# A change to a kernel

A Trainium2 kernel in Tile for eight cores. Each change is traced through the code before it is run; then its result is given, and at the end why.

## The inputs

From the reference program:

~~~python
D_MODEL = 1024
BATCH = 1
SEQ = 1024
DEPTH = 1
HEAD_DIM = 64
DIFF_HEADS = 4
DIFF_WIDTH = DIFF_HEADS * 2 * HEAD_DIM
NSA_HEADS = 8
NSA_KV_HEADS = 2
NSA_GROUP = NSA_HEADS // NSA_KV_HEADS
NSA_WIDTH = NSA_HEADS * HEAD_DIM
NSA_KV_WIDTH = NSA_KV_HEADS * HEAD_DIM
CMP_BLOCK = 32
CMP_STRIDE = 16
CMP_HIDDEN = 128
SEL_BLOCK = 64
SEL_TOPN = 16
WINDOW = 512
N_GATES = 3 * NSA_HEADS
Q_BLOCK = 128
SEL_Q_BLOCK = 32
MIX_WIDTH = DIFF_WIDTH + NSA_WIDTH
D_FF = -(-8 * D_MODEL // (3 * 256)) * 256
N_ALIBI = DIFF_HEADS + NSA_HEADS
LN_EPS = 1e-5
RMS_EPS = 1e-5
NEG_INF = -1e30
DEEPNORM_ALPHA = (2.0 * DEPTH) ** 0.25
DEEPNORM_BETA = (8.0 * DEPTH) ** -0.25
OFF_DQ = 0
OFF_DK = OFF_DQ + DIFF_WIDTH
OFF_DV = OFF_DK + DIFF_WIDTH
OFF_NQ = OFF_DV + DIFF_WIDTH
OFF_CK = OFF_NQ + NSA_WIDTH
OFF_CV = OFF_CK + NSA_KV_WIDTH
OFF_SK = OFF_CV + NSA_KV_WIDTH
OFF_SV = OFF_SK + NSA_KV_WIDTH
OFF_WK = OFF_SV + NSA_KV_WIDTH
OFF_WV = OFF_WK + NSA_KV_WIDTH
N_IN = OFF_G + N_GATES
~~~

The reference program's inputs, by name, type and shape, before any split over the cores:

~~~text
x: bfloat16 [1, 1024, 1024]
w_in: bfloat16 [1, 1024, 2840]
diff_lq1: bfloat16 [1, 64]
diff_lk1: bfloat16 [1, 64]
diff_lq2: bfloat16 [1, 64]
diff_lk2: bfloat16 [1, 64]
diff_subln_g: bfloat16 [1, 128]
cmp_pe_k: bfloat16 [1, 32, 64]
cmp_w1_k: bfloat16 [1, 2048, 128]
cmp_w2_k: bfloat16 [1, 128, 64]
cmp_pe_v: bfloat16 [1, 32, 64]
cmp_w1_v: bfloat16 [1, 2048, 128]
cmp_w2_v: bfloat16 [1, 128, 64]
w_out: bfloat16 [1, 1024, 1024]
ln1_g: bfloat16 [1, 1024]
ln1_b: bfloat16 [1, 1024]
w_gate: bfloat16 [1, 1024, 2816]
w_up: bfloat16 [1, 1024, 2816]
w_down: bfloat16 [1, 2816, 1024]
ln2_g: bfloat16 [1, 1024]
ln2_b: bfloat16 [1, 1024]
~~~

## The kernel

This version passes the check below. Parts that the changes do not touch are left out, as marked.

~~~python
import contextlib
import numpy as np
import ml_dtypes
import concourse.bass as bass
from concourse import mybir
from concourse.replica_groups import get_cc_xor_peer_info
F32 = mybir.dt.float32
BF = mybir.dt.bfloat16
ACT = mybir.ActivationFunctionType
ALU = mybir.AluOpType
GROUPS = [list(range(8))]
ALPHA = 2.0 ** 0.25
NEG = float(np.float32(ml_dtypes.bfloat16(-1e30)))
# ... lines 14 to 17 left out
    return {}
def _split3(a):
    a = a.astype(np.float64)
    out = []
    for _ in range(3):
        t = a.astype(ml_dtypes.bfloat16)
        out.append(t)
        a = a - t.astype(np.float64)
# ... lines 26 to 37 stand in the diff
    tri_c = np.where(f <= p, NEG, 0.0)
    eye = np.eye(128)
    cm = np.concatenate([eye, tri_a, tri_c], 1).astype(ml_dtypes.bfloat16)
    mc = np.where((16 * n + 31)[None, :] <= pos[:, None], 0.0, NEG)
    mc = mc.reshape(8, 128, 63).transpose(1, 0, 2).reshape(128, 504)
    ah = float(ml_dtypes.bfloat16(ALPHA))
    cm2 = np.concatenate([eye * ah, eye * (ALPHA - ah), mc], 1).astype(ml_dtypes.bfloat16)
    n = np.arange(64)
    mcT = np.where((16 * n + 31 + (n == 63) * 9999)[:, None] <= pos[None, :], 0.0, -1e30).astype(ml_dtypes.bfloat16)
    return aux, cm, cm2, mcT
def kernel(tc, ins, outs):
    nc = tc.nc
    out = outs[0]
    PE, V, S, G, SP = nc.tensor, nc.vector, nc.scalar, nc.gpsimd, nc.sync
    aux_np, cm_np, cm2_np, mcT_np = _tables()
    aux_d = nc.inline_tensor(aux_np, name="tab_aux")
# ... lines 54 to 57 left out
    pid = nc.sync.partition_id()
    pid_v = nc.vector.partition_id()
    pid_g = nc.gpsimd.partition_id()
    with contextlib.ExitStack() as es:
        cst = es.enter_context(tc.sbuf_pool(name="cst", bufs=1))
        p1s = contextlib.ExitStack()
        wk = p1s.enter_context(tc.sbuf_pool(name="a1", bufs=1))
        psA = contextlib.ExitStack()
        ps = psA.enter_context(tc.psum_pool(name="ps", bufs=1))
        phase = [0]
        def big():
            if phase[0]:
                return ps.tile([128, 512], F32, name="s", tag="s", bufs=4)
            return ps.tile([128, 1024], F32, name="big", tag="big", bufs=3)
        def sm(shape, dt=F32, tag="o"):
            return ps.tile(shape, dt, name=tag, tag=tag, bufs=1)
        def after(a, b, cls=mybir.DependencyClass.NoSync):
            tc.add_manual_dep(a.ins, b.ins.name, mybir.DependencyInfo(cls, mybir.DependencyReason.DATA), reason="queue order")
            return a
        chunks = [(c, min(512, DFF - c)) for c in range(0, DFF, 512)]
        wgu = [cst.tile([128, 2, 8, 512], BF, name="wgu%d" % i, tag="wgu%d" % i) for i in range(4)]
        w_o = cst.tile([128, 8, 1024], BF, name="w_o")
        cm = cst.tile([128, 384], BF, name="cm")
        ident, triA, triC = [cm[:, 128 * k:128 * k + 128] for k in range(3)]
# ... lines 82 to 89 left out
        lncf = cst.tile([128, 2, 8], F32, name="lncf")
        mhalf = cst.tile([128, 8], F32, name="mhalf")
        snd_d = cst.tile([128, 8, 128], BF, name="snd_d")
        rcv_d = cst.tile([128, 8, 128], BF, name="rcv_d")
        snd_n = cst.tile([128, 8, 64], BF, name="snd_n")
        rcv_n = cst.tile([128, 8, 64], BF, name="rcv_n")
        xT = wk.tile([128, 8, 1024], BF, name="xT", tag="xT", bufs=1)
        wA = wk.tile([128, 8, 128], BF, name="wA")
        wB = wk.tile([128, 8, 128], BF, name="wB")
        wV = wk.tile([128, 8, 164], BF, name="wV")
        xs = [wk.tile([128, 4608], BF, name="x_sb", tag="PT%d" % b, bufs=1)[:, 0:4096].rearrange("p (b d) -> p b d", b=4) for b in range(2)]
        ksnd = wk.tile([128, 1024], BF, name="ksnd", tag="ksnd", bufs=1)[0:64, :]
# ... lines 102 to 104 left out
        qD, kD = [wk.tile([128, 1024], BF, name=n) for n in ("qD", "kD")]
        dvx = wk.tile([128, 8, 129], BF, name="dvx")
        w1 = wk.tile([128, 2, 16, 128], BF, name="w1")
# ... lines 108 to 111 left out
        mcT = wk.tile([128, 1024], BF, name="mcT")
        qC, qS, qW, kS, kW = [wk.tile([128, 1024], BF, name=n) for n in ("qC", "qS", "qW", "kS", "kW")]
# ... lines 114 to 116 left out
        xr = x[0, :, :].rearrange("(b p) d -> p b d", p=128)
        def ldx(b):
            SP.dma_start(out=xs[b // 4][:, b % 4:b % 4 + 2, :], in_=xr[:, b:b + 2, :])
        def ldw(dst, off, n):
            SP.dma_start(out=dst, in_=w_in[0, :, bass.ds(off, n)].rearrange("(k p) c -> p k c", p=128))
        grp, r, hd = pid // 4, pid % 4, pid // 2
        SP.dma_start(out=cm[:], in_=cm_d[:, :])
        ldx(0)
# ... lines 125 to 133 stand in the diff
        S.activation(dsq[:, 0:1], dsq[:, 3:4], ACT.Exp)
        dyn = wk.tile([128, 16], BF, name="dyn")
        V.memset(dyn[:], 0.0)
        V.tensor_copy(dyn[:, 8:9], dyn[:, bass.ds((pid_v // 4) * 4, 1)])
# ... lines 138 to 151 stand in the diff
        hh = wk.tile([128, 2, 128], BF, name="hh")
        kcT = wk.tile([128, 128], BF, name="kcT")
        vc = wk.tile([128, 65], BF, name="vc")
        mC = wk.tile([128, 8, 128], BF, name="mC")
        G.memset(mC[:], 0.0)
        G.memset(hh[:], 0.0)
        G.memset(kcT[:], 0.0)
        G.memset(kcT[64:65, 0:63], 1.0)
        G.memset(vc[:, 64:65], 0.0)
        G.memset(vc[0:64, 64:65], 1.0)
        G.memset(mhalf[:], -0.5)
        epsc = cst.tile([128, 1], F32, name="epsc")
        G.memset(epsc[:], 1e-5)
# ... lines 165 to 172 stand in the diff
        def ldcmp(k, nm):
            SP.dma_start(out=w2[:, 64 * k:64 * k + 64], in_=ins["cmp_w2_" + nm][0, :, :])
            SP.dma_start(out=pe[16 * k:16 * k + 16, :], in_=ins["cmp_pe_" + nm][0, :, :].rearrange("(c a) d -> c (a d)", a=2))
        ldcmp(0, "k")
        ldcmp(1, "v")
        SP.dma_start(out=cm2[:], in_=cm2_d[:, :])
        SP.dma_start(out=mcT[0:64, :], in_=mcT_d[:, :])
        SP.dma_start(out=xo[:], in_=x[0, bass.ds(pid * 128, 128), :])
        for k, nm in enumerate(("diff_lq1", "diff_lk1", "diff_lq2", "diff_lk2")):
            SP.dma_start(out=lqs[:, k, :], in_=ins[nm][0:1, :].to_broadcast([128, 64]))
        SP.dma_start(out=lnc[:, 0, :], in_=ins["ln1_g"][0, :].rearrange("(k p) -> p k", p=128))
        SP.dma_start(out=lnc[:, 1, :], in_=ins["ln1_b"][0, :].rearrange("(k p) -> p k", p=128))
        SP.dma_start(out=subg[:], in_=ins["diff_subln_g"][0, :].rearrange("(p a) -> p a", a=1))
        wor = ins["w_out"][0, :, :].rearrange("(k p) c -> p k c", p=128)
        wr = [ins[nm][0, :, :].rearrange("(k p) c -> p k c", p=128) for nm in ("w_gate", "w_up")]
        def gu(ci):
            c, n = chunks[ci]
            return [(wgu[ci][:, a, k:k + 4, 0:n], wr[a][:, k:k + 4, c:c + n]) for k in (0, 4) for a in range(2)]
        def first(ap):
            return ap[0:1, 0, 0:1]
        pieces = [(w1[:, k, :, :], ins["cmp_w1_" + nm][0, :, :].rearrange("(c p) h -> p c h", p=128)) for k, nm in enumerate(("k", "v"))]
        pieces += [(w_o[:, k:k + 2, :], wor[:, k:k + 2, :]) for k in range(0, 8, 2)]
        for ci in range(4):
            pieces += gu(ci)
# ... lines 197 to 217 stand in the diff
                for k in range(8):
                    PE.matmul(pt[:, b - b0, :], lhsT=xT[:, k, b * 128:(b + 1) * 128], rhs=wV[:, k, 0:163], start=(k == 0), stop=(k == 7))
            m = b1 - b0
            V.tensor_copy(vsnd[:, b0:b1, :], pt[:, 0:m, 128:160])
            V.tensor_copy(dvx[:, b0:b1, 0:128], pt[:, 0:m, 0:128])
            V.tensor_copy(gt[:, b0:b1, :], pt[:, 0:m, 160:163])
        def keep(ap, pattern, cm, op):
            pin(G.affine_select(out=ap, in_=ap, pattern=pattern, compare_op=op, fill=0.0, base=0, channel_multiplier=cm))
        lastp = [None]
        def pin(op):
            if lastp[0] is not None:
                after(op, lastp[0])
            lastp[0] = op
            return op
        def ring():
            Task.nring += 1
            b = (Task.nring - 1) % 6 * 1024
            return PTN[:, b:b + 1024]
        class Task:
            cnt = nring = 0
# ... lines 238 to 243 stand in the diff
            def p1(s):
                i, n = s.i, s.n
# ... lines 246 to 258 stand in the diff
            def pm(s):
                mp = sm([128, 128], tag="mp")
                i = s.i
                PE.matmul(mp[:], lhsT=s.mz[:], rhs=ident, start=True, stop=True)
# ... lines 263 to 280 stand in the diff
            def pv(s, o, vx, dv):
                for j in range(s.lo, s.i + 1):
                    a = (j - s.lo) * 128
                    PE.matmul(o, lhsT=s.PT[:, a:a + 128], rhs=vx[:, j, 0:dv + 1], start=(j == s.lo), stop=(j == s.i))
        class Pair:
            def __init__(s, qT, kT, win):
                s.qT, s.kT = qT, kT
                s.t = [Task(qT, kT, i, win, None) for i in (0, 1)]
            def p1(s):
                sp = big()
                for i, o in ((1, 0), (0, 256)):
# ... lines 292 to 302 stand in the diff
            def pm(s):
                mp = sm([128, 256], tag="mp")
                for i in range(2):
                    PE.matmul(mp[:, i * 128:(i + 1) * 128], lhsT=s.t[i].mz[:], rhs=ident, start=True, stop=True)
                S.copy(s.qT[64:65, 0:256], mp[64:65, :])
# ... lines 308 to 332 stand in the diff
        PTN = wk.tile([128, 6144], BF, name="PTN", tag="xT", bufs=1)
        D, off = [], 0
        for i in range(8):
            D.append(Task(qD, kD, i, False, PTD[:, off:off + (i + 1) * 128]))
            off += (i + 1) * 128
        seq = list(D)
        for i in range(7, 1, -1):
            seq += [Task(qS, kS, i, False, None), Task(qW, kW, i, True, None)]
        seq += [Pair(qS, kS, False), Pair(qW, kW, True)]
        st = {}
        gv = (pid_v // 4) * 4
        gvg = (pid_g // 4) * 4
        def share(dst, k, cut=0, E=V, g=gv):
            E.tensor_copy(dst, kall[:, bass.ds(g + k, 1), cut:1024].rearrange("p a t -> p (a t)"))
# ... lines 347 to 349 left out
        def pvD(i):
            o = sm([128, 2, 129])
            for a in range(2):
                D[i + a].pv(o[:, a, :], dvx, 128)
            rr = rl[:, i:i + 2, 0:1]
            V.reciprocal(rr, o[:, :, 128:129])
            for a in range(2):
                S.activation(snd_d[:, i + a, :], o[:, a, 0:128], ACT.Identity, scale=rl[:, i + a, 0:1])
        def pvN(i0):
            o = sm([128, 2, 2, 65]) if i0 else big()[:, 0:260].rearrange("p (a b c) -> p a b c", a=2, b=2)
            for a in (1, 0):
                i = i0 + a
                L, W = (seq[22 - 2 * i], seq[23 - 2 * i]) if i > 1 else (seq[20].t[i], seq[21].t[i])
                L.pv(o[:, a, 0, :], svx, 64)
                W.pv(o[:, a, 1, :], wvx, 64)
            rr = rl[:, i0:i0 + 2, 1:3]
            rec = V.reciprocal(rr, o[:, :, :, 64])
            if i0 == 0:
                after(rec, st["odn_i"])
            V.tensor_tensor(out=rr, in0=rr, in1=gt[:, i0:i0 + 2, 1:3], op=ALU.mult)
            if i0 > 2:
                V.tensor_tensor(out=accN[:, i0:i0 + 2], in0=o[:, :, :, 0:64], in1=rr.rearrange("p a (b c) -> p a b c", c=1).to_broadcast([128, 2, 2, 64]), op=ALU.mult)
                V.tensor_tensor(out=accN[:, i0:i0 + 2, 0, :], in0=accN[:, i0:i0 + 2, 0, :], in1=accN[:, i0:i0 + 2, 1, :], op=ALU.add)
                return
            for b in range(2):
                for a in (1, 0):
                    st["snd"] = V.scalar_tensor_tensor(out=(accN[:, i0 + a, 0, :], snd_n[:, i0 + a, :])[b], in0=o[:, a, b, 0:64], scalar=rl[:, i0 + a, 1 + b:2 + b],
                                                       in1=(acc[:, i0 + a, :], accN[:, i0 + a, 0, :])[b], op0=ALU.mult, op1=ALU.add)
        def cmp_1():
            peT = wk.tile([128, 32], BF, name="peT")
            ptp = sm([128, 32], BF)
# ... lines 381 to 398 stand in the diff
            V.tensor_tensor(out=h2[:], in0=hx[:], in1=hx[:], op=ALU.mult)
            V.tensor_scalar(h2[:], h2[:], 0.044715, 1.0, op0=ALU.mult, op1=ALU.add)
            V.tensor_tensor(out=h2[:], in0=h2[:], in1=hx[:], op=ALU.mult)
            st["hx"], st["h2"] = hx, h2
        def cmp_3():
            S.activation(st["h2"][:], st["h2"][:], ACT.Tanh, scale=float(np.sqrt(2.0 / np.pi)))
        def cmp_4():
            hx, h2 = st["hx"], st["h2"]
            V.tensor_scalar(h2[:], h2[:], 1.0, 0.5, op0=ALU.add, op1=ALU.mult)
            V.tensor_tensor(out=hh[:, :, 0:63], in0=h2[:], in1=hx[:], op=ALU.mult)
        def cmp_5():
            kp = sm([128, 2, 64])
            PE.matmul(kp[:, 0, 0:63], lhsT=w2[:], rhs=hh[:, 0, 0:63], start=True, stop=True)
            PE.matmul(kp[:, 1, :], lhsT=hh[:, 1, :], rhs=w2[:, 64:128], start=True, stop=True)
            V.tensor_copy(kcT[0:64, 0:63], kp[0:64, 0, 0:63])
            V.tensor_copy(vc[:, 0:64], kp[:, 1, :])
        def cmp_6():
# ... lines 416 to 422 stand in the diff
            PTc = wk.tile([128, 1024], BF, name="PTc")
            V.memset(PTc[:, 0:31], 0.0)
            st["PTc"] = PTc
            for i in range(8):
                PE.matmul(mp[:, i * 128:(i + 1) * 128], lhsT=mC[:, i, :], rhs=ident, start=True, stop=True)
            S.copy(qC[64:65, 0:512], mp[64:65, 0:512])
            V.tensor_copy(qC[64:65, 512:1024], mp[64:65, 512:1024])
        def cmp_8():
# ... lines 431 to 438 stand in the diff
            o = big()[:, 0:260].rearrange("p (a c) -> p a c", a=4)
            for a in range(4):
                PE.matmul(o[:, a, :], lhsT=PTc[:, (i0 + a) * 128:(i0 + a + 1) * 128], rhs=vc[:], start=True, stop=True)
            rr = rl[:, i0:i0 + 4, 3:4]
            V.tensor_scalar(rr, o[:, :, 64:65], 1e-30, None, op0=ALU.max)
            V.reciprocal(rr, rr)
            V.tensor_tensor(out=rr, in0=rr, in1=gt[:, i0:i0 + 4, 0:1], op=ALU.mult)
            V.tensor_tensor(out=acc[:, i0:i0 + 4, :], in0=o[:, :, 0:64], in1=rr.to_broadcast([128, 4, 64]), op=ALU.mult)
        oT = cst.tile([128, 8, 128], BF, name="oT")
        def lamf():
            lscr = wk.tile([128, 64], F32, name="lscr")
            for k in range(2):
                V.scalar_tensor_tensor(out=lscr[:], in0=lqs[:, 2 * k, :], scalar=1.0, in1=lqs[:, 2 * k + 1, :], op0=ALU.mult, op1=ALU.mult, accum_out=lam[:, k:k + 1])
            S.activation(lam[:, 0:2], lam[:, 0:2], ACT.Exp)
            V.tensor_tensor(out=lam[:, 2:3], in0=lam[:, 1:2], in1=lam[:, 0:1], op=ALU.subtract)
            V.tensor_scalar(lam[:, 3:4], lam[:, 2:3], -0.2, None, op0=ALU.add)
            V.tensor_scalar(subgf[:], subg[:], 0.8, None, op0=ALU.mult)
            V.tensor_copy(lncf[:], lnc[:])
        def rms_steps():
            od = wk.tile([128, 4, 128], F32, name="od")
            rd = rcv_d[:].rearrange("p (h c) e -> p h c e", c=2)
            pin(G.tensor_tensor(out=od[:], in0=rd[:, :, 1, :], in1=lam[:, 3:4].rearrange("p (h a) -> p h a", a=1).to_broadcast([128, 4, 128]), op=ALU.mult))
            yield
            pin(G.tensor_tensor(out=od[:], in0=od[:], in1=rd[:, :, 0, :], op=ALU.add))
# ... lines 463 to 484 left out
        def rms_b():
            odn = st["odn"]
            tp = big().bitcast(BF)[:, 0:512].rearrange("p (h t) -> p h t", h=4)
            for h in range(4):
                PE.transpose(tp[:, h, :], odn[:, h, :], ident)
            S.activation(oT[:, 0:4, :], tp, ACT.Identity, scale=subgf[:])
        ccs = contextlib.ExitStack()
        cc = ccs.enter_context(tc.collective(replica_groups=GROUPS, shared_outs=[kall[:], vall[:], rcv_d[:], rcv_n[:]], sems=4))
        i1 = cc.remote_dma_broadcast_einops(kall[:], ksnd, remote_sem=cc.sems[0], repeat="R p f -> S p R f")
        cc.wait_inc(cc.sems[0], i1, acquire=[kall[:]])
        def exchange():
            for k in range(2):
                share(ck2[0:64, k, :], k, 0, G, gvg)
                share(ck2[64:128, k, 0:1023], k, 1, G, gvg)
            i2 = cc.remote_dma_broadcast_einops(vall[:].rearrange("p r b c -> p r (b c)"), vsnd[:].rearrange("p b c -> p (b c)"), remote_sem=cc.sems[1], repeat="R p f -> S p R f")
            cc.wait_inc(cc.sems[1], i2, acquire=[vall[:]])
        def ext_k():
            share(kS[0:64, :], 2)
            share(kW[0:64, :], 3)
        def ext_v():
            for dst, k in ((svx, 0), (wvx, 2)):
                V.tensor_copy(dst[:, :, 0:64].rearrange("p b (a c) -> p b a c", a=2), vall[:, bass.ds(gv + k, 2), :, :].rearrange("p a b c -> p b a c"))
        def a2a(dst, src, k):
            st["inc%d" % k] = cc.remote_dma_broadcast_einops(dst[:], src[:], remote_sem=cc.sems[k], rearrange="R P S F -> S P R F")
        def a2a_w(dst, k):
            cc.wait_inc(cc.sems[k], st["inc%d" % k], acquire=[dst[:]])
        def gates():
            S.activation(gt[:], gt[:], ACT.Exp, scale=-1.0)
            V.tensor_scalar(gt[:], gt[:], 1.0, None, op0=ALU.add)
            V.reciprocal(gt[:], gt[:])
        def addN(i0, E):
# ... lines 516 to 531 stand in the diff
            if 1 <= k:
                seq[k - 1].pm()
                if k != 3 and len(pieces) > 2:
                    feed(seq[k - 1].red)
            if 2 <= k:
                seq[k - 2].p2()
            for f in extra.get(k, ()):
                f()
            rms({14: 1, 15: 1, 16: 1, 17: 2}.get(k, 0))
# ... lines 541 to 549 stand in the diff
            if k < 23:
                seq[k - 1].pm()
                if len(pieces) > 2:
                    feed(seq[k - 1].red)
            for j in {19: (16,), 20: (17,), 21: (18,), 22: (19, 20)}.get(k, ()):
                seq[j].p2()
# ... lines 556 to 566 stand in the diff
        S.activation(dsq[:, 0:1], snd_n[:, 0, 0:1], ACT.Sqrt, scale=0.0, bias=epsc[:])
        last = [None]
        def ld(out, in_):
            d = SP.dma_start(out=out, in_=in_)
            if last[0] is not None:
                after(d, last[0])
            last[0] = d
        for dst, src in pieces:
            ld(dst, src)
            after(last[0], st["snd"], mybir.DependencyClass.Sync)
        p1s.close()
# ... lines 578 to 589 stand in the diff
                PE.matmul(t[:], lhsT=lhsT, rhs=rhs, start=True, stop=True)
        spin(3, ident, snd_n[:].rearrange("p a b -> p (a b)"))
        wgu += [wk.tile([128, 2, 8, n], BF, name="wgu%d" % ci) for ci, n in ((4, 512), (5, 256))]
        w_d = [wk.tile([128, 4, 1024], BF, name="w_d%d" % i) for i in range(6)]
        lnr = wk.tile([128, 4, 1024], BF, name="lnr")
        for dst, src in gu(4):
            ld(dst, src)
        for k, nm in enumerate(("ln1_g", "ln1_b", "ln2_g", "ln2_b")):
            ld(lnr[:, k, :], ins[nm][0:1, :].to_broadcast([128, 1024]))
# ... lines 599 to 601 left out
                ld(w_d[i][:, k % 4:k % 4 + 2, :], wdr[:, k:k + 2, :])
        ldd(0)
        ldd(1)
        for dst, src in gu(5):
            ld(dst, src)
        for i in range(2, 6):
            ldd(i)
        tp = bank("tp", (128, 4, 128), BF)
# ... lines 610 to 620 stand in the diff
            mv = wk.tile([128, 5], F32, name="mv" + name)
            V.bn_aggr(mv[:, 0:2], st[:].rearrange("p a b -> p (a b)"))
            S.activation(mv[:, 2:3], mv[:, 1:2], ACT.Sqrt, bias=epsc[:])
            V.reciprocal(mv[:, 3:4], mv[:, 2:3])
# ... lines 625 to 652 stand in the diff
            for k in range(k0, k1):
                PE.matmul(fo[j][:], lhsT=hT[:, k, :], rhs=w_d[k // 4][:, k % 4, c0:c1], start=(k == 0), stop=(k == 21))
# ... lines 655 to 666 stand in the diff
            if 2 <= ci < 5:
                for j in range(3):
                    down(ci * 4 - 8, ci * 4 - 4, j)
        S.activation(dsq[:, 2:3], sg[:, 0:1], ACT.Sqrt, scale=0.0, bias=epsc[:])
        y2 = [wk.tile([128, 512], F32, name="y2%d" % h) for h in range(2)]
        st2 = wk.tile([128, 4, 6], F32, name="st2")
        def tail(i, j, c0, c1):
            h, o = fcol[j][0] // 512, fcol[j][0]
            y = y2[h][:, (o + c0) % 512:(o + c0) % 512 + c1 - c0]
            V.scalar_tensor_tensor(out=y, in0=xra[:, o + c0:o + c1], scalar=ALPHA, in1=fo[j][:, c0:c1], op0=ALU.mult, op1=ALU.add)
# ... lines 677 to 679 left out
        tail(1, 0, 256, 512)
        for j in (1, 2):
            down(12, 22, j)
            tail(1 + j, j, 0, 256)
        mv2, nmr2 = ln_finish(st2, "2")
        z = [wk.tile([128, 512], BF, name="z%d" % h) for h in range(2)]
        zt = [wk.tile([128, 512], BF, name="zt%d" % h) for h in range(2)]
# ... lines 687 to 698 stand in the diff
                if rank:
                    peer = get_cc_xor_peer_info(arm.logical, rank, node_id_4=arm.node_id_4)
                    for h in range(2):
                        cc.remote_dma(zall[:, rank, h * 512:(h + 1) * 512], z[h][:], remote_sem=cc.sems[h],
                                      pid=peer.peer_pid, routing_id=peer.peer_routing_id, dma_engine_mask=peer.peer_dma_mask)
                else:
                    cc.wait_entry_barrier(synchronizes=[zall[:]])
# ... lines 706 to 710 left out
        for h in range(2):
            sl = slice(h * 512, (h + 1) * 512)
            ld(out[0, 128:1024, sl].rearrange("(r p) f -> p r f", p=128), zall[:, 1:8, sl])
~~~

## The check

Each version is built for the chip and then run in the instruction-level simulator with its race detector on. The run must end, and the outputs must be finite and agree with the reference within bounds. A version can fail by a data race, a semaphore race, a deadlock, NaN or inf, wrong values, a read of memory that it has not written, or a refusal by the build. The simulator fills memory that was never written with NaN and refuses most reads of bytes that still belong to an earlier tile. Tile gives a tile its slot at its first write; tiles of one tag take their slots in the order in which the code first writes them, while other ready work may be reordered; a deadlock over slots is found when the kernel is built.

## Change 1, to the kernel above

~~~diff
--- before.py
+++ after.py
@@ -26,12 +26,13 @@
     return np.stack(out)
 def _tables():
     slopes = (2.0 ** (-8.0 * (np.arange(12) + 1) / 12)).astype(np.float32).astype(np.float64)
-    aux = np.ones((8, 2, 12, 1024), ml_dtypes.bfloat16)
+    aux = np.ones((8, 2, 14, 1024), ml_dtypes.bfloat16)
+    aux[:, :, 0] = 0
     pos = np.arange(1024)
     for c in range(8):
         for k, sl in enumerate((slopes[c // 2], slopes[4 + c])):
-            aux[c, k, 0:3] = _split3(-8 * sl * pos)
-            aux[c, k, 9:12] = _split3(8 * sl * pos)
+            aux[c, k, 1:4] = _split3(-8 * sl * pos)
+            aux[c, k, 11:14] = _split3(8 * sl * pos)
     n = np.arange(63)
     p, f = np.arange(128)[:, None], np.arange(128)[None, :]
     tri_a = np.where(f > p, NEG, 0.0)
@@ -125,9 +126,9 @@
         ldx(2)
         ldw(wA[:, :, 0:64], pid * 64 + OFF_DQ, 64)
         ldw(wA[:, :, 64:128], pid * 64 + OFF_DK, 64)
-        ldx(4)
         ldw(wB[:, :, 0:64], pid * 64 + OFF_NQ, 64)
         ldw(wB[:, :, 64:128], grp * 64 + r * 128 + (r // 3) * 128 + OFF_CK, 64)
+        ldx(4)
         ldx(6)
         dsq = cst.tile([128, 4], F32, name="dsq")
         V.memset(dsq[:], 1.0)
@@ -138,14 +139,10 @@
         G.tensor_copy(dyn[:, 9:10], dyn[:, bass.ds((pid_g // 4) * 4, 1)])
         wup = wk.tile([128, 512], BF, name="wup")
         V.memset(wup[:], 0.0)
+        mark0 = len(nc.cur_bb.bb.instructions)
         wps = big()
         for k in range(8):
             PE.matmul(wps[:, 0:512], lhsT=wup[:, 0:128], rhs=wup[:], start=True, stop=True)
-        for t in (qD, kD, qS, kS, kW, qC, qW):
-            V.memset(t[64:128, :], 0.0)
-        G.memset(mcT[64:128, :], 0.0)
-        for t in (kD, kS, kW):
-            G.memset(t[64:65, :], 1.0)
         mz = [wk.tile([128, 128], BF, name="mz%d" % i) for i in range(6)]
         for t in mz:
             G.memset(t[:], 0.0)
@@ -165,8 +162,8 @@
         G.memset(dvx[:, :, 128:129], 1.0)
         G.memset(svx[:, :, 64:65], 1.0)
         G.memset(wvx[:, :, 64:65], 1.0)
-        for t, k, q in ((qD, 0, 0), (kD, 0, 6), (qS, 1, 0), (kS, 1, 6), (kW, 1, 6), (qW, 1, 0)):
-            SP.dma_start(out=t[65:71, :], in_=aux_d[bass.ds(pid, 1), k, q:q + 6, :].rearrange("a r c -> (a r) c"))
+        for t, k, q in ((qD, 0, 0), (kD, 0, 7), (qS, 1, 0), (kS, 1, 7), (kW, 1, 7), (qW, 1, 0), (qC, 1, 0)):
+            SP.dma_start(out=t[64:71, :], in_=aux_d[bass.ds(pid, 1), k, q:q + 7, :].rearrange("a r c -> (a r) c"))
         ldw(wV[:, :, 0:128], hd * 128 + OFF_DV, 128)
         ldw(wV[:, :, 128:160], grp * 64 + (r % 2) * 32 + (r // 2) * 256 + OFF_SV, 32)
         ldw(wV[:, :, 160:163], pid * 3 + OFF_G, 3)
@@ -197,21 +194,18 @@
         def feed(m):
             dst, src = pieces.pop(0)
             after(SP.dma_start(out=dst, in_=src), m, mybir.DependencyClass.Sync)
-        def xpose(b, tag, prev=None):
+        def xpose(b, tag, cp):
             pt = sm([128, 8, 128], BF, tag=tag) if tag != "big" else big()[:, 0:512].bitcast(BF).rearrange("p (k t) -> p k t", k=8)
             for k in range(8):
-                t = PE.transpose(pt[:, k, :], xs[b // 4][:, b % 4, k * 128:(k + 1) * 128], ident)
-                if prev is not None:
-                    after(t, prev)
-            cp = V.tensor_copy if b % 2 == 0 else S.copy
+                PE.transpose(pt[:, k, :], xs[b // 4][:, b % 4, k * 128:(k + 1) * 128], ident)
             cp(xT[:, :, b * 128:(b + 1) * 128], pt[:])
-        def projT(w, h, dsts, cp):
+        def projT(w, cuts, dsts, cp):
             pt = big()
-            for k in range(8):
-                mm = PE.matmul(pt[:, 0:512], lhsT=w[:, k, :], rhs=xT[:, k, h * 512:(h + 1) * 512], start=(k == 0), stop=(k == 7))
+            for c0, c1 in zip(cuts, cuts[1:]):
+                for k in range(8):
+                    PE.matmul(pt[:, c0 % 512:c0 % 512 + c1 - c0], lhsT=w[:, k, :], rhs=xT[:, k, c0:c1], start=(k == 0), stop=(k == 7))
             for lo, dst in dsts:
-                cp(dst[0:64, h * 512:(h + 1) * 512], pt[lo:lo + 64, 0:512])
-            return mm
+                cp(dst[0:64, cuts[0]:cuts[-1]], pt[lo:lo + 64, 0:512])
         def projV(b0, b1, tag):
             pt = sm([128, 3, 163], tag=tag)
             for b in range(b0, b1):
@@ -238,6 +232,7 @@
             def __init__(s, qT, kT, i, win, PT):
                 s.__dict__.update(locals())
                 s.ring = PT is None
+                s.pmask = s.ring or i >= 4
                 s.lo = max(0, i - 4) if win else 0
                 s.n = (i - s.lo + 1) * 128
                 s.far = win and i >= 4
@@ -246,13 +241,13 @@
                 s.mz = mz[Task.cnt % 6]
                 s.mcol = s.mz[:, 64:65]
                 Task.cnt += 1
-                q = s.qT[:, i * 128:(i + 1) * 128]
+                q = s.qT[0:71, i * 128:(i + 1) * 128]
                 sp = big()
                 d = n - 128
                 cuts = sorted({0, d, n} | ({128} if s.far else set()) | {c for c in range(0, n, 512)})
                 for c, e in zip(cuts, cuts[1:]):
                     msk = triA if c == d else (triC if s.far and c == 0 else None)
-                    PE.matmul(sp[:, c:e], lhsT=q, rhs=s.kT[:, s.lo * 128 + c:s.lo * 128 + e], start=True, stop=msk is None)
+                    PE.matmul(sp[:, c:e], lhsT=q, rhs=s.kT[0:71, s.lo * 128 + c:s.lo * 128 + e], start=True, stop=msk is None)
                     if msk is not None:
                         PE.matmul(sp[:, c:e], lhsT=ident, rhs=msk, start=False, stop=True)
                 s.red = V.tensor_reduce(out=s.mcol, in_=sp[:, 0:n], axis=mybir.AxisListType.X, op=ALU.max, negate=True)
@@ -263,18 +258,18 @@
                 S.copy(s.qT[64:65, i * 128:(i + 1) * 128], mp[64:65, :])
             def p2(s):
                 i, n = s.i, s.n
-                q = s.qT[:, i * 128:(i + 1) * 128]
+                q = s.qT[0:71, i * 128:(i + 1) * 128]
                 sp = big()
                 for j in range(s.lo, i + 1):
                     o = sp[:, (j - s.lo) * 128:(j - s.lo + 1) * 128]
-                    msk = None if s.ring else triA if j == i else None
-                    PE.matmul(o, lhsT=s.kT[:, j * 128:(j + 1) * 128], rhs=q, start=True, stop=msk is None)
+                    msk = None if s.pmask else triA if j == i else None
+                    PE.matmul(o, lhsT=s.kT[0:71, j * 128:(j + 1) * 128], rhs=q, start=True, stop=msk is None)
                     if msk is not None:
                         PE.matmul(o, lhsT=msk, rhs=ident, start=False, stop=True)
                 if s.ring and s.PT is None:
                     s.PT = ring()
                 S.activation(s.PT[:, 0:n], sp[:, 0:n], ACT.Exp, scale=0.125)
-                if s.ring:
+                if s.pmask:
                     keep(s.PT[:, n - 128:n], [[1, 128]], -1, ALU.is_ge)
                     if s.far:
                         keep(s.PT[:, 0:128], [[-1, 128]], 1, ALU.is_gt)
@@ -292,11 +287,11 @@
                     t = s.t[i]
                     t.mz = mz[Task.cnt % 6]
                     Task.cnt += 1
-                    q = s.qT[:, i * 128:(i + 1) * 128]
+                    q = s.qT[0:71, i * 128:(i + 1) * 128]
                     d = o + i * 128
                     if i:
-                        PE.matmul(sp[:, o:d], lhsT=q, rhs=s.kT[:, 0:128], start=True, stop=True)
-                    PE.matmul(sp[:, d:d + 128], lhsT=q, rhs=s.kT[:, i * 128:i * 128 + 128], start=True, stop=False)
+                        PE.matmul(sp[:, o:d], lhsT=q, rhs=s.kT[0:71, 0:128], start=True, stop=True)
+                    PE.matmul(sp[:, d:d + 128], lhsT=q, rhs=s.kT[0:71, i * 128:i * 128 + 128], start=True, stop=False)
                     PE.matmul(sp[:, d:d + 128], lhsT=ident, rhs=triA, start=False, stop=True)
                 for i, o in ((1, 0), (0, 256)):
                     s.red = V.tensor_reduce(out=s.t[i].mz[:, 64:65], in_=sp[:, o:o + 128 + i * 128], axis=mybir.AxisListType.X, op=ALU.max, negate=True)
@@ -308,25 +303,30 @@
             def p2(s):
                 sp = big()
                 for n, (i, j) in enumerate(((1, 0), (1, 1), (0, 0))):
-                    PE.matmul(sp[:, n * 128:(n + 1) * 128], lhsT=s.kT[:, j * 128:(j + 1) * 128], rhs=s.qT[:, i * 128:(i + 1) * 128], start=True, stop=True)
+                    PE.matmul(sp[:, n * 128:(n + 1) * 128], lhsT=s.kT[0:71, j * 128:(j + 1) * 128], rhs=s.qT[0:71, i * 128:(i + 1) * 128], start=True, stop=True)
                 PT = ring()
                 S.activation(PT[:, 0:384], sp[:, 0:384], ACT.Exp, scale=0.125)
                 keep(PT[:, 128:384].rearrange("p (a f) -> p a f", a=2), [[0, 2], [1, 128]], -1, ALU.is_ge)
                 s.t[1].PT, s.t[0].PT = PT[:, 0:256], PT[:, 256:384]
+        def pin_pe(mark):
+            mms = [i for i in list(nc.cur_bb.bb.instructions)[mark:] if i.engine == mybir.EngineType.PE]
+            for a, b in zip(mms, mms[1:]):
+                tc.add_manual_dep(b, a.name, mybir.DependencyInfo(mybir.DependencyClass.NoSync, mybir.DependencyReason.DATA), reason="queue order")
         evB = [(64, ksnd), (0, qS)]
         evA = [(0, qD), (64, kD)]
-        xpose(0, "o")
-        xpose(1, "mp")
-        xpose(2, "big")
-        xpose(3, "big")
-        m0 = projT(wA, 0, evA, S.copy)
-        xpose(4, "o", m0)
-        xpose(5, "mp", m0)
-        m1 = projT(wB, 0, evB, V.tensor_copy)
-        xpose(6, "o", m1)
-        xpose(7, "mp", m1)
-        projT(wB, 1, evB, V.tensor_copy)
-        projT(wA, 1, evA, S.copy)
+        xpose(0, "o", V.tensor_copy)
+        xpose(1, "mp", S.copy)
+        xpose(2, "big", V.tensor_copy)
+        xpose(3, "big", V.tensor_copy)
+        projT(wA, (0, 256, 512), evA, S.copy)
+        projT(wB, (0, 512), evB, S.copy)
+        xpose(4, "o", V.tensor_copy)
+        xpose(5, "mp", V.tensor_copy)
+        xpose(6, "big", S.copy)
+        xpose(7, "o", V.tensor_copy)
+        projT(wB, (512, 768, 1024), evB, V.tensor_copy)
+        projT(wA, (512, 1024), evA, S.copy)
+        pin_pe(mark0)
         for t in (qW, qC):
             V.tensor_copy(t[0:64, :], qS[0:64, :])
         PTD = wk.tile([128, 4608], BF, name="PTD", tag="PT0", bufs=1)
@@ -381,18 +381,20 @@
             PE.transpose(ptp[:], pe[:], ident[0:32, 0:32])
             V.tensor_copy(peT[:], ptp[:])
             st["peT"] = peT
-        def cmp_2():
-            peT = st["peT"]
-            hp = sm([128, 2, 64])
-            for kv in range(2):
+        def cmp_2(kv):
+                peT = st["peT"]
+                if kv == 0:
+                    st["hs"] = wk.tile([128, 2, 64], F32, name="hs")
+                hp = sm([128, 64])
                 cview = ck2[:, kv, :].rearrange("p (n l) -> p l n", l=16)
                 for c in range(16):
                     l = 2 * c
-                    PE.matmul(hp[:, kv, 0:63], lhsT=w1[:, kv, c, :], rhs=cview[:, l % 16, l // 16:l // 16 + 63], start=(c == 0), stop=(c == 15))
+                    PE.matmul(hp[:, 0:63], lhsT=w1[:, kv, c, :], rhs=cview[:, l % 16, l // 16:l // 16 + 63], start=(c == 0), stop=(c == 15))
                 for c in range(16):
-                    PE.matmul(hp[:, kv, 63:64], lhsT=w1[:, kv, c, :], rhs=peT[:, 16 * kv + c:16 * kv + c + 1], start=(c == 0), stop=(c == 15))
-            hs = wk.tile([128, 2, 64], F32, name="hs")
-            V.tensor_copy(hs[:], hp[:])
+                    PE.matmul(hp[:, 63:64], lhsT=w1[:, kv, c, :], rhs=peT[:, 16 * kv + c:16 * kv + c + 1], start=(c == 0), stop=(c == 15))
+                V.tensor_copy(st["hs"][:, kv, :], hp[:])
+        def cmp_2b():
+            hs = st["hs"]
             hx = wk.tile([128, 2, 63], F32, name="hx")
             V.tensor_tensor(out=hx[:], in0=hs[:, :, 0:63], in1=hs[:, :, 63:64].to_broadcast([128, 2, 63]), op=ALU.add)
             h2 = wk.tile([128, 2, 63], F32, name="h2")
@@ -416,7 +418,7 @@
             sp = sm([128, 8, 64])
             for i in range(8):
                 PE.matmul(sp[:, i, 0:63], lhsT=ident, rhs=mc[:, i, :], start=True, stop=False)
-                PE.matmul(sp[:, i, 0:63], lhsT=qC[:, i * 128:(i + 1) * 128], rhs=kcT[:, 0:63], start=False, stop=True)
+                PE.matmul(sp[:, i, 0:63], lhsT=qC[0:65, i * 128:(i + 1) * 128], rhs=kcT[0:65, 0:63], start=False, stop=True)
             V.tensor_reduce(out=mC[:, :, 64], in_=sp[:, :, 0:63], axis=mybir.AxisListType.X, op=ALU.max, negate=True)
         def cmp_7():
             mp = big()
@@ -431,8 +433,8 @@
             PTc = st["PTc"]
             sp = big()
             for c in (0, 512):
-                PE.matmul(sp[:, c:c + 512], lhsT=ident, rhs=mcT[:, c:c + 512], start=True, stop=False)
-                PE.matmul(sp[:, c:c + 512], lhsT=kcT[:], rhs=qC[:, c:c + 512], start=False, stop=True)
+                PE.matmul(sp[:, c:c + 512], lhsT=ident[0:64, :], rhs=mcT[0:64, c:c + 512], start=True, stop=False)
+                PE.matmul(sp[:, c:c + 512], lhsT=kcT[0:65, :], rhs=qC[0:65, c:c + 512], start=False, stop=True)
             S.activation(PTc[:, 31:1024], sp[:, 31:1024], ACT.Exp, scale=0.125)
         def cmp_9(i0):
             PTc = st["PTc"]
@@ -516,16 +518,19 @@
             st["snd"] = E.tensor_tensor(out=snd_n[:, i0:i0 + 2, :], in0=accN[:, i0:i0 + 2, 0, :], in1=acc[:, i0:i0 + 2, :], op=ALU.add)
         def mixop(*ops):
             for h, k in ops:
-                sl = slice(h * 512, (h + 1) * 512)
+                if h == 2 and k < 0:
+                    mix.append(sm([128, 256]))
+                sl = slice(*fcol[h])
                 if k < 0:
                     PE.matmul(mix[h][:], lhsT=alh, rhs=xo[:, sl], start=True, stop=False)
                     PE.matmul(mix[h][:], lhsT=all_, rhs=xo[:, sl], start=False, stop=False)
                 else:
                     PE.matmul(mix[h][:], lhsT=oT[:, k, :], rhs=w_o[:, k, sl], start=False, stop=False)
+        fcol = [(0, 512), (512, 768), (768, 1024)]
         mix = []
         extra = {0: [lambda: projV(0, 3, "o")], 1: [lambda: projV(3, 6, "mp")], 2: [lambda: projV(6, 8, "o")], 3: [exchange, gates, cmp_1],
-                 4: [lambda: pvD(0), lamf], 6: [lambda: pvD(2), ext_k], 8: [lambda: pvD(4), ext_v], 9: [cmp_2], 10: [lambda: pvD(6), cmp_3], 11: [lambda: a2a(rcv_d, snd_d, 2), cmp_4], 12: [cmp_5],
-                 13: [cmp_6, lambda: a2a_w(rcv_d, 2)], 15: [lambda: pvN(6), cmp_7], 17: [cmp_8],
+                 4: [lambda: pvD(0), lamf], 6: [lambda: pvD(2), ext_k], 8: [lambda: pvD(4), ext_v], 7: [lambda: cmp_2(0)], 9: [lambda: cmp_2(1), cmp_2b], 10: [lambda: pvD(6), cmp_3], 11: [lambda: a2a(rcv_d, snd_d, 2), cmp_4], 12: [cmp_5],
+                 13: [cmp_6, lambda: a2a_w(rcv_d, 2)], 14: [cmp_7], 15: [lambda: pvN(6)], 16: [cmp_8],
                  }
         for k in range(18):
             seq[k].p1()
@@ -541,9 +546,8 @@
         psA.close()
         ps = es.enter_context(tc.psum_pool(name="psB", bufs=1, reuse_waits="tile"))
         phase[0] = 1
-        mix += [ps.tile([128, 512], F32, name="mx", tag="mx", bufs=2) for h in range(2)]
-        code = nc.cur_bb.bb.instructions
-        mark = len(code)
+        mix += [ps.tile([128, 512 - 256 * h], F32, name="mx", tag="mx", bufs=2) for h in range(2)]
+        mark = len(nc.cur_bb.bb.instructions)
         for k in range(18, 24):
             if k < 22:
                 seq[k].p1()
@@ -556,11 +560,9 @@
             rms({18: 1, 19: 1, 20: 1, 21: 9}.get(k, 0))
             for f in {18: [lambda: cmp_9(0)], 19: [lambda: pvN(4)], 20: [lambda: cmp_9(4), lambda: mixop((0, -1))],
                       21: [lambda: addN(6, V), lambda: addN(4, V), lambda: mixop((1, -1))], 22: [],
-                      23: [lambda: pvN(2), seq[21].p2, rms_b, lambda: pvN(0), lambda: mixop(*[(h, k) for h in range(2) for k in range(4)])]}[k]:
+                      23: [lambda: pvN(2), seq[21].p2, rms_b, lambda: pvN(0), lambda: mixop(*[(h, k) for h in range(2) for k in range(4)]), lambda: mixop(*[(2, k) for k in range(-1, 4)])]}[k]:
                 f()
-        mms = [i for i in list(code)[mark:] if i.engine == mybir.EngineType.PE]
-        for a, b in zip(mms, mms[1:]):
-            tc.add_manual_dep(b, a.name, mybir.DependencyInfo(mybir.DependencyClass.NoSync, mybir.DependencyReason.DATA), reason="queue order")
+        pin_pe(mark)
         a2a(rcv_n, snd_n, 3)
         a2a_w(rcv_n, 3)
         ccs.close()
@@ -578,12 +580,10 @@
         wk = es.enter_context(tc.sbuf_pool(name="a2", bufs=1, reuse_waits="tile"))
         def bank(tag, shape=(128, 512), dt=F32):
             if tag == "tp":
-                bank.n += 1
-                return ps.tile(list(shape), dt, name="tp", tag="mp" if bank.n > 3 else ("o", "mp")[bank.n % 2], bufs=1)
+                return ps.tile(list(shape), dt, name="tp", tag="mp", bufs=1)
             if tag in "gu":
                 tag = "s"
             return ps.tile(list(shape), dt, name=tag, tag=tag, bufs=4 if tag == "s" else 2)
-        bank.n = 0
         def spin(n, lhsT, rhs):
             t = bank("s")
             for k in range(n):
@@ -610,11 +610,10 @@
         for h in range(4):
             PE.transpose(tp[:, h, :], rcv_n[:, 2 * h:2 * h + 2, :].rearrange("p a b -> p (a b)"), ident)
         V.tensor_copy(oT[:, 4:8, :], tp[:])
-        st1 = wk.tile([128, 2, 6], F32, name="st1")
-        for h in range(2):
-            sl = slice(h * 512, (h + 1) * 512)
+        st1 = wk.tile([128, 3, 6], F32, name="st1")
+        for h in range(3):
             for k in range(4, 8):
-                PE.matmul(mix[h][:], lhsT=oT[:, k, :], rhs=w_o[:, k, sl], start=False, stop=(k == 7))
+                PE.matmul(mix[h][:], lhsT=oT[:, k, :], rhs=w_o[:, k, slice(*fcol[h])], start=False, stop=(k == 7))
             V.bn_stats(st1[:, h, :], mix[h][:])
         spin(8, oT[:, 7, :], w_o[:, 7, 0:512])
         def ln_finish(st, name):
@@ -625,28 +624,31 @@
             V.scalar_tensor_tensor(out=mv[:, 4:5], in0=mv[:, 0:1], scalar=-1.0, in1=mv[:, 3:4], op0=ALU.mult, op1=ALU.mult)
             return mv, mv[:, 4:5]
         mv1, nmr1 = ln_finish(st1, "1")
-        xn = [wk.tile([128, 512], BF, name="xn%d" % h) for h in range(2)]
-        x1T = [wk.tile([128, 4, 128], BF, name="x1T%d" % h) for h in range(2)]
-        V.tensor_scalar(xn[0][:], mix[0][:], mv1[:, 0:1], mv1[:, 3:4], op0=ALU.subtract, op1=ALU.mult)
-        S.activation(xn[1][:], mix[1][:], ACT.Identity, bias=nmr1, scale=mv1[:, 3:4])
-        for h in range(2):
-            tp = bank("tp", (128, 4, 128), BF)
-            for k in range(4):
-                PE.transpose(tp[:, k, :], xn[h][:, k * 128:(k + 1) * 128], ident)
-            for k in range(4):
-                kk = 4 * h + k
-                if h == 0:
-                    V.tensor_scalar(x1T[h][:, k, :], tp[:, k, :], lncf[:, 0, kk:kk + 1], lncf[:, 1, kk:kk + 1], op0=ALU.mult, op1=ALU.add)
+        xn = [wk.tile([128, 256], BF, name="xn%d" % q) for q in range(4)]
+        x1T = [wk.tile([128, 2, 128], BF, name="x1T%d" % q) for q in range(4)]
+        mq = [mix[0][:, 0:256], mix[0][:, 256:512], mix[1][:], mix[2][:]]
+        for q in (0, 1):
+            V.tensor_scalar(xn[q][:], mq[q], mv1[:, 0:1], mv1[:, 3:4], op0=ALU.subtract, op1=ALU.mult)
+        for q in (2, 3):
+            S.activation(xn[q][:], mq[q], ACT.Identity, bias=nmr1, scale=mv1[:, 3:4])
+        QO = (0, 2, 1, 3)
+        for q in QO:
+            tp = bank("tp", (128, 2, 128), BF) if q == 0 else bank("s")[:, 0:128].bitcast(BF).rearrange("p (a b) -> p a b", a=2)
+            for k in range(2):
+                PE.transpose(tp[:, k, :], xn[q][:, k * 128:(k + 1) * 128], ident)
+            for k in range(2):
+                kk = 2 * q + k
+                if q < 2:
+                    V.tensor_scalar(x1T[q][:, k, :], tp[:, k, :], lncf[:, 0, kk:kk + 1], lncf[:, 1, kk:kk + 1], op0=ALU.mult, op1=ALU.add)
                 else:
-                    S.activation(x1T[h][:, k, :], tp[:, k, :], ACT.Identity, bias=lncf[:, 1, kk:kk + 1], scale=lncf[:, 0, kk:kk + 1])
-        S.activation(dsq[:, 1:2], x1T[1][:, 3, 0:1], ACT.Silu, scale=0.0)
+                    S.activation(x1T[q][:, k, :], tp[:, k, :], ACT.Identity, bias=lncf[:, 1, kk:kk + 1], scale=lncf[:, 0, kk:kk + 1])
+        S.activation(dsq[:, 1:2], x1T[3][:, 1, 0:1], ACT.Silu, scale=0.0)
         xra = wk.tile([128, 1024], F32, name="xra")
-        for h in range(2):
-            sl = slice(h * 512, (h + 1) * 512)
-            G.tensor_tensor(out=xra[:, sl], in0=xn[h][:], in1=lnr[:, 0, sl], op=ALU.mult)
+        for q in range(4):
+            sl = slice(q * 256, (q + 1) * 256)
+            G.tensor_tensor(out=xra[:, sl], in0=xn[q][:], in1=lnr[:, 0, sl], op=ALU.mult)
             G.tensor_tensor(out=xra[:, sl], in0=xra[:, sl], in1=lnr[:, 1, sl], op=ALU.add)
         fo = [bank("mx"), bank("mx", (128, 256)), ps.tile([128, 256], F32, name="fo2", tag="o", bufs=1)]
-        fcol = [(0, 512), (512, 768), (768, 1024)]
         hT = wk.tile([128, 22, 128], BF, name="hT")
         def down(k0, k1, j):
             c0, c1 = fcol[j]
@@ -655,12 +657,12 @@
         for ci, (c, n) in enumerate(chunks):
             gu = [bank("g"), bank("u")]
             nb = n // 128
-            for h in ((0, 8),) if ci else ((0, 4), (4, 8)):
+            for ks in (range(8),) if ci else [(2 * q, 2 * q + 1) for q in QO]:
                 for a in range(2):
                     for b in range(nb):
                         bs = slice(b * 128, (b + 1) * 128)
-                        for k in range(*h):
-                            PE.matmul(gu[a][:, bs], lhsT=wgu[ci][:, a, k, bs], rhs=x1T[k // 4][:, k % 4, :], start=(k == 0 and (ci > 0 or b == 0)), stop=(k == 7 and (ci > 0 or b == nb - 1)))
+                        for k in ks:
+                            PE.matmul(gu[a][:, bs], lhsT=wgu[ci][:, a, k, bs], rhs=x1T[k // 2][:, k % 2, :], start=(k == 0 and (ci > 0 or b == 0)), stop=(k == 7 and (ci > 0 or b == nb - 1)))
             sg = wk.tile([128, 512], BF, name="sg", tag="sg", bufs=2)
             S.activation(sg[:, 0:n], gu[0][:, 0:n], ACT.Silu)
             V.tensor_tensor(out=hT[:, ci * 4:ci * 4 + nb, :].rearrange("p a b -> p (a b)"), in0=sg[:, 0:n], in1=gu[1][:, 0:n], op=ALU.mult)
@@ -687,12 +689,13 @@
         zu = [wk.tile([128, 512], BF, name="zu%d" % h) for h in range(2)]
         zall = cst.tile([128, 8, 1024], BF, name="zall", tag="wgu0")
         G.memset(zall[:, 1:8, :], 0.0)
+        S.activation(zt[0][:, 256:512], y2[0][:, 256:512], ACT.Identity, bias=nmr2, scale=mv2[:, 3:4])
         S.activation(zt[1][:], y2[1][:], ACT.Identity, bias=nmr2, scale=mv2[:, 3:4])
-        V.tensor_scalar(zt[0][:], y2[0][:], mv2[:, 0:1], mv2[:, 3:4], op0=ALU.subtract, op1=ALU.mult)
+        prev = V.tensor_scalar(zt[0][:, 0:256], y2[0][:, 0:256], mv2[:, 0:1], mv2[:, 3:4], op0=ALU.subtract, op1=ALU.mult)
         for h in range(2):
             sl = slice(h * 512, (h + 1) * 512)
-            V.tensor_tensor(out=zu[h][:], in0=zt[h][:], in1=lnr[:, 2, sl], op=ALU.mult)
-            V.tensor_tensor(out=z[h][:], in0=zu[h][:], in1=lnr[:, 3, sl], op=ALU.add)
+            prev = after(V.tensor_tensor(out=zu[h][:], in0=zt[h][:], in1=lnr[:, 2, sl], op=ALU.mult), prev)
+            prev = after(V.tensor_tensor(out=z[h][:], in0=zu[h][:], in1=lnr[:, 3, sl], op=ALU.add), prev)
         with tc.collective(replica_groups=GROUPS, shared_outs=[zall[:]], sems=2) as cc:
             for arm in tc.SwitchCoreId([mybir.EngineType.Pool]):
                 rank = arm.logical % 8
~~~

### Trace

1. Hunks in diff order.
   - `_tables`: `aux` grows to 14 rows.
   - `ldx(4)` moves behind the `wB` loads.
   - `mark0` is added; memsets of rows 64:128 of qD, kD, qS, kS, kW, qC, qW and `mcT` go. The aux DMAs now fill `t[64:71]`, with qC added.
   - `xpose`/`projT` take `cp`/`cuts` and are reordered; `pin_pe` is added.
   - `pmask`: D tasks with i >= 4 are masked by `keep`. Operands are cut to `[0:71]`, `[0:65]`, `[0:64]`.
   - `cmp_2` is split in two, and cmp_7 and cmp_8 move a trip earlier.
   - `mix` becomes three tiles, the third in tag "o"; "tp" keeps tag "mp" only.
   - `st1` is [128,3,6]; `xn`/`x1T` become quarters, with tp tiles in tag "s"; the k order of chunk 0 changes.
   - The final `zt[0]` is split over S and V, with a V chain.

2. Tables. Row 0 is 0, rows 1:4 hold the negative split, rows 4 to 10 are ones, and rows 11:14 hold the positive split. Queries take 0:7, so partition 64 is 0, 65 to 67 the split, 68 to 70 ones. Keys take 7:14, so 64 is 1, 65 to 67 ones, 68 to 70 the split. The products match the earlier rows 65 to 70 and the removed `G.memset(t[64:65, :], 1.0)`.

3. Does any read still touch unwritten rows 71:128? p1, p2, Pair.p1 and Pair.p2 all read `[0:71]`. cmp_6 and cmp_8 read `qC[0:65]`, whose rows 0:64 come from `V.tensor_copy(t[0:64, :], qS[0:64, :])` and row 64 from the new DMA. kS/kW rows 0:64 come from `share`, kD and qD from `evA`. `mcT[0:64]` is filled by DMA. Every byte has a writer.

4. cmp_8: output rows 64 to 127 previously took zero from mcT. Now `ident[0:64, :]` has zero columns 64:128, and kcT columns 64:128 are memset to 0, so the score is 0 and exp gives 1. The vc rows there are zero, both from hh's zero columns and from the memset of column 64. The value is unchanged. K of 64 then 65 in one group both begin at row 0, with overlapping row groups; the skill's PSUM page warns of different row tiles in one bank. These are not disjoint row tiles, and matmuls complete in program order (Trainium skill, TensorE page).

5. Front-end order and slots. "big" has three slots: wps 0, xpose(2) 1, xpose(3) 2, wA first half 0, wB first half 1, xpose(6) 2, wB second half 0, wA second half 1. "o" serves xpose 0, 4, 7; "mp" serves 1 and 5. Could `pin_pe(mark0)` close a cycle? Its edges follow code order, and each slot's previous owner is evacuated by V or S from earlier PE work only. `ldx(4)` depends on no PE work. No cycle.

6. `projT` cuts: (0,256,512) writes columns 0:256, then 256:512 of one bank. The second start=True clears bits, not data, and the first group has finished its eight k trips. For (512,768,1024), `c0 % 512` gives 0 and 256; for (512,1024) it gives 0:512. The copy of `pt[lo:lo+64, 0:512]` is fully written.

7. `pmask`. D[4] has n = 640; p2 writes five 128-blocks without triA, exp writes PT[:, 0:640], then keep covers columns 512:640 with f - p >= 0, rows being keys. That is the causal triangle. Can exp overflow first? The largest diff slope is 0.63, times 127 gives about 80, while bf16 and fp32 overflow near 88.7. The row maximum, which covers the diagonal, is subtracted, so a score gap above about 8 would be needed. `keep` at k = 6 to 9 precedes pvD(4) at 8 (D[4], D[5] done at 6, 7) and pvD(6) at 10. The pin chain on G follows code order.

8. cmp_2: `peT` is made at k=3, w1 pieces are fed at k=1 and 2, ck2 is written in `exchange` at 3. kv=0 at 7 makes `hs`, kv=1 at 9 fills the other half, then cmp_2b reads both. hp [128,64]: columns 0:63 finish before the start on 63:64. Tag "o" is used by pvD(2), hp, pvD(4), hp, pvD(6), each evacuated. cmp_7 at 14 follows cmp_6 at 13, and cmp_8 at 16 follows cmp_7's qC row. All precede cmp_9 at 18.

9. PSUM in psB: s 4, mx 2, o 1, mp 1, eight banks in all. The third mix tile is first written at k=23 after pvN(2)'s "o" tile; the pinned PE chain has pvN(2), p2, rms_b, pvN(0), then mix[2]. The wait is on V's reads of pvN(2), which need nothing from mix[2]. Does anything later take "o" while mix[2] is open? "tp" is "mp" only now, spin uses "s", and `fo2` is first written by `down` at ci=2, after xn[3] has read mix[2]. It closes. `mix.append` gives index 2, since two entries were added before.

10. Statistics: chunks of 512, 256, 256 enter one `bn_aggr`. Are unequal chunks weighted? Six values per chunk fit count, mean and scaled variance for two halves, which would weight correctly. The Trainium skill does not say. The visible st2 uses only 256-wide pieces, so this stays a small doubt.

11. Quarters: q=0 uses "mp", free after the oT copy; q=2, 1, 3 use "s" tiles, [:, 0:128] F32 viewed as 256 bf16, two by 128. Chunk 0 then runs k = 0,1,4,5,2,3,6,7. start falls at k=0, b=0 only; b=1..3 at k=0 find clear bits and overwrite; later k accumulate; stop at k=7 is in the final trip. `x1T[k // 2][:, k % 2, :]` with k=5 gives x1T[2], half 1, matching kk=5. The "s" slots rotate through spins, three tps, then g and u, each released by V or S.

12. End: S writes `zt[0]` 256:512 with bias nmr2, V writes 0:256 by subtract and multiply; these agree algebraically. The V chain is zt0, zu0, z0, zu1, z1; zt[1] comes from S and waits on nothing later in the chain. Residual xra quarters cover 0:1024.

13. No fault follows from the printed lines. The riskiest new access is mix[2] in tag "o" across the exchange; it is closed by `name="tp", tag="mp"` and by fo2's late first write. Remaining doubt lies in the unequal bn_stats chunks and in the unmasked exp. The forecast is a pass.

Verdict before the run: it passes the check (chance of passing: 77 in 100).

### Result

The version passed the check.

## Why change 1 passed

A near version read memory that it had not written, or went out of bounds:

~~~text
concourse.bass_interp.WorkerFailure: Worker process crashed during simulation: 1 (exit code 1), 2 (exit code 1), 3 (exit code 1), 4 (exit code 1), 5 (exit code 1), 6 (exit code 1), 7 (exit code 1), 8 (exit code 1)
Worker 1 raised RuntimeError: Attempt to read data for sbuf tensor qD_137 (id: 34) accessed memory that's partially uninitialized
(The other workers' errors are in this exception's `raised`, and on stderr.)
~~~

From that version to this one:

~~~diff
--- before.py
+++ after.py
@@ -27,10 +27,11 @@
 def _tables():
     slopes = (2.0 ** (-8.0 * (np.arange(12) + 1) / 12)).astype(np.float32).astype(np.float64)
-    aux = np.ones((8, 2, 12, 1024), ml_dtypes.bfloat16)
+    aux = np.ones((8, 2, 14, 1024), ml_dtypes.bfloat16)
+    aux[:, :, 0] = 0
     pos = np.arange(1024)
     for c in range(8):
         for k, sl in enumerate((slopes[c // 2], slopes[4 + c])):
-            aux[c, k, 0:3] = _split3(-8 * sl * pos)
-            aux[c, k, 9:12] = _split3(8 * sl * pos)
+            aux[c, k, 1:4] = _split3(-8 * sl * pos)
+            aux[c, k, 11:14] = _split3(8 * sl * pos)
     n = np.arange(63)
     p, f = np.arange(128)[:, None], np.arange(128)[None, :]
@@ -143,6 +144,4 @@
         for k in range(8):
             PE.matmul(wps[:, 0:512], lhsT=wup[:, 0:128], rhs=wup[:], start=True, stop=True)
-        for t in (kD, kS, kW):
-            G.memset(t[64:65, :], 1.0)
         mz = [wk.tile([128, 128], BF, name="mz%d" % i) for i in range(6)]
         for t in mz:
@@ -164,6 +163,6 @@
         G.memset(svx[:, :, 64:65], 1.0)
         G.memset(wvx[:, :, 64:65], 1.0)
-        for t, k, q in ((qD, 0, 0), (kD, 0, 6), (qS, 1, 0), (kS, 1, 6), (kW, 1, 6), (qW, 1, 0)):
-            SP.dma_start(out=t[65:71, :], in_=aux_d[bass.ds(pid, 1), k, q:q + 6, :].rearrange("a r c -> (a r) c"))
+        for t, k, q in ((qD, 0, 0), (kD, 0, 7), (qS, 1, 0), (kS, 1, 7), (kW, 1, 7), (qW, 1, 0), (qC, 1, 0)):
+            SP.dma_start(out=t[64:71, :], in_=aux_d[bass.ds(pid, 1), k, q:q + 7, :].rearrange("a r c -> (a r) c"))
         ldw(wV[:, :, 0:128], hd * 128 + OFF_DV, 128)
         ldw(wV[:, :, 128:160], grp * 64 + (r % 2) * 32 + (r // 2) * 256 + OFF_SV, 32)
~~~

The easiest place to break was partition 64 of the query tensors. The change removes `V.memset(t[64:128, :], 0.0)` over qD, kD, qS, kS, kW, qC and qW, while `p1` still reads `q = s.qT[0:71, i * 128:(i + 1) * 128]` before `pm` writes row 64 with `S.copy(s.qT[64:65, ...], mp[64:65, :])`. The first score pass therefore needs a value in row 64 that nothing on chip has produced yet.

The line that keeps it right is `SP.dma_start(out=t[64:71, :], ...)` with seven rows, together with `aux[:, :, 0] = 0`, which makes the query's row 64 zero, and qC added to the list for cmp_6's `qC[0:65]` read.

The near version had lost the memset too, but its DMA still began at `t[65:71]` and only kD, kS and kW got row 64, by `G.memset(t[64:65, :], 1.0)`. Its message names `qD_137`, "partially uninitialized": rows 0:64 and 65:71 have writers, row 64 has none. The reading instruction is not named; in the printed lines only the D tasks read qD, and their first read of it is in `p1`. In the kernel before the change, the memset of rows 64:128 protected that row.

The deciding rule comes from the check: a version can fail by a read of memory that it has not written.

The trace in hindsight. The forecast was right. Steps 2 and 3 decided it: row 0 of the table is 0 and lands on partition 64, and every `[0:71]` and `qC[0:65]` read has a writer. Recounts agree: query rows 0:7, key rows 7:14 with the split at 11:14 on partitions 68 to 70, and PSUM 4+2+1+1 banks.

The steps that the forecast rests on hold, but two clauses about slots are false: step 5 has every earlier owner of a slot evacuated by V or S, and step 11 has each "s" tile released by V or S, while `wps` and the `spin` tiles have no V or S reader in the printed lines, so the last matmul into each frees it. Neither slip adds a wait or changes the outcome. Step 3 did not single out row 64 before `pm` as the hazard, though it named the DMA that fills it for qC.

The pass settles step 10's doubt over unequal `bn_stats` chunks for the simulator, and step 7's overflow doubt for the test's inputs. The build found no deadlock over the "s" slots of step 11; the silicon is not run.

To carry over. When a blanket memset is dropped and operands are narrowed to the used partitions, list each partition in the narrowed slice and name its writer before the first read, including a row that a later step overwrites.
